# A change to a kernel

A Trainium2 kernel in Tile for eight cores. Each change is traced through the code before it is run; then its result is given, and at the end why.

## The inputs

From the reference program:

~~~python
D_MODEL = 1024
BATCH = 1
SEQ = 512
DEPTH = 1
ATTN_GROUPS = ((128, 1), (512, 4), (2048, 16))
N_ATTN_GROUPS = len(ATTN_GROUPS)
HEADS_PER_GROUP = 6
ATTN_HEADS = N_ATTN_GROUPS * HEADS_PER_GROUP
HEAD_DIM = 64
ATTN_WIDTH = ATTN_HEADS * HEAD_DIM
ATTN_OUT_WIDTH = HEADS_PER_GROUP * HEAD_DIM
REL_BUCKETS = 32
REL_MAX_DISTANCE = 2048
POOL_WINDOWS = (2, 4, 8, 16)
POOL_WIDTH = D_MODEL
POOL_GROUP = POOL_WIDTH // len(POOL_WINDOWS)
SSD_INNER = D_MODEL
SSD_HEAD_DIM = 64
SSD_HEADS = SSD_INNER // SSD_HEAD_DIM
SSD_GROUPS = 2
SSD_STATE = 128
SSD_CONV = 4
SSD_CHUNK = 128
SSD_XBC = SSD_INNER + 2 * SSD_GROUPS * SSD_STATE
D_FF = 2816
FFN_CONV = 3
N_BRANCH = 3
NORM_EPS = 1e-6
IN_SPLIT_SIZES = (ATTN_WIDTH, ATTN_WIDTH, ATTN_WIDTH, POOL_WIDTH, SSD_INNER, SSD_XBC, SSD_HEADS, N_BRANCH * D_MODEL)
IN_WIDTH = sum(IN_SPLIT_SIZES)
kernel_name = "hybrid_gated_dilattn_pool_ssd_trunk"
~~~

The reference program's inputs, by name, type and shape, before any split over the cores:

~~~text
x: bfloat16 [1, 512, 1024]
rel_bias: bfloat16 [32, 18]
ln1_g: bfloat16 [1, 1024]
w_in: bfloat16 [1, 1024, 10128]
b_gate: bfloat16 [1, 3072]
w_a: bfloat16 [1, 384, 1024]
pool_w: bfloat16 [1, 4, 256, 256]
pool_scale: bfloat16 [1, 1024]
w_b: bfloat16 [1, 1024, 1024]
ssd_conv_w: bfloat16 [1, 4, 1536]
ssd_conv_b: bfloat16 [1, 1536]
ssd_dt_bias: bfloat16 [1, 16]
ssd_a_log: bfloat16 [1, 16]
ssd_d: bfloat16 [1, 16]
ssd_norm_w: bfloat16 [1, 1024]
w_c: bfloat16 [1, 1024, 1024]
w_o: bfloat16 [1, 1024, 1024]
ln2_g: bfloat16 [1, 1024]
ffn_w_up: bfloat16 [1, 1024, 5632]
ffn_conv_w: bfloat16 [1, 3, 5632]
ffn_conv_b: bfloat16 [1, 5632]
ffn_w_down: bfloat16 [1, 2816, 1024]
final_g: bfloat16 [1024]
~~~

## The kernel

This version passes the check below. Parts that the changes do not touch are left out, as marked.

~~~python
import math
from contextlib import ExitStack
import numpy as np
import ml_dtypes
import concourse.bass as bass
from concourse import mybir
BF = mybir.dt.bfloat16
F32 = mybir.dt.float32
ALU = mybir.AluOpType
ACT = mybir.ActivationFunctionType
AX = mybir.AxisListType
GROUPS = [list(range(8))]
EPS = 1e-6
NEG = -1.0e30
BUCKETS = 32
MAXDIST = 2048
KT = 8
TOK = 512
OWN = 64
def input_shard_spec():
    eight = ("core_a", "core_b", "hbm")
    return {
        "b_gate": (None, eight),
        "ssd_dt_bias": (None, eight),
        "ssd_a_log": (None, eight),
        "ssd_d": (None, eight),
        "ffn_w_down": (None, eight, None),
    }
def _bucket(dist):
    half = BUCKETS // 2
    nf = np.maximum(dist, 1).astype(np.float32)
    large = half + (np.log(nf / np.float32(half)) / np.float32(math.log(MAXDIST / half))
                    * np.float32(BUCKETS - half)).astype(np.int32)
    return np.where(dist < half, dist, np.minimum(large, BUCKETS - 1))
# ... lines 35 to 48 left out
def _pool_bands():
    out = np.zeros((4, 128, 272), np.float32)
    k = np.arange(128)[:, None]
    t = np.arange(128)[None, :]
    for gi, w in enumerate((2, 4, 8, 16)):
        inside = ((t - k) >= 0) & ((t - k) < w)
        out[gi, :, 0:128] = inside / np.minimum(t + 1, w) - (t == k)
        out[gi, :, 128:256] = inside / w - (t == k)
        far = t[:, :16] + 128 - k
        out[gi, :, 256:272] = ((far >= 0) & (far < w)) / w
    return out.astype(ml_dtypes.bfloat16)
def kernel(tc, ins, outs):
    nc = tc.nc
    pid = nc.partition_id()
    hh = pid // 4
    res = pid % 4
    ds = bass.ds
    def mm(out, lhsT, rhs, start=True, stop=True):
        nc.tensor.matmul(out, lhsT, rhs, start=start, stop=stop)
    onehot_d = nc.inline_tensor(_bias_onehot(), name="bias_onehot")
    side_d = nc.inline_tensor(np.repeat(np.eye(2, dtype=np.float32), 64, axis=0), name="side")
    bands_d = nc.inline_tensor(_pool_bands(), name="pool_bands")
    scr = nc.dram_tensor("bias_rows", [6 * 1536], BF)
    ET = mybir.EngineType
    with ExitStack() as outer:
        outer.enter_context(tc.manual_schedule(engines={ET.PE, ET.Activation, ET.SP}))
        sb = outer.enter_context(tc.sbuf_pool(name="sb", bufs=1))
        psp = outer.enter_context(tc.psum_pool(name="ps", bufs=8))
        ctx = ExitStack()
        cur = [sb]
        def T(shape, dt, name):
            return cur[0].tile(shape, dt, name=name)
        def PS(shape=(128, 512), dt=F32, name="ps"):
            return psp.tile(list(shape), dt, name=name, tag="ps")
        pw = T([128, 4, 2, 256], BF, "pw")
        wb = T([128, KT, 1024], BF, "wb")
        wc = T([128, KT, 1024], BF, "wc")
        wa = T([96, 4, 1024], BF, "wa")
        wo = T([128, KT, 1024], BF, "wo")
        snd_p = T([128, 8, OWN], BF, "snd_p")
        snd_s = T([128, 8, OWN], BF, "snd_s")
        snd_a = T([96, 2, 8, 16], BF, "snd_a")
        snd_g = T([128, 8, 3, OWN], BF, "snd_g")
        ident = T([128, 128], BF, "ident")
        ones = T([128, 128], BF, "ones")
        mhalf = T([128, 4], F32, "mhalf")
        epsc = T([128, 1], F32, "epsc")
        pv = T([128, 64], F32, "pv")
        frow = T([8, 352], BF, "frow")
        rp = T([128, 8, OWN], BF, "rp")
        rs = T([128, 8, OWN], BF, "rs")
        ra = T([96, 8, 2, 16], BF, "ra")
        rg = T([128, 8, 3, OWN], BF, "rg")
        warm = T([128, 4], F32, "warm")
        sq = T([128, KT, OWN], BF, "sq")
        ysw = T([128, KT, OWN], BF, "ysw")
        ysn = T([128, 2, 4, OWN], BF, "ysn")
        nrm = T([128, 2, OWN], F32, "nrm")
        qT = T([128, KT, OWN], BF, "qT")
        xoT = T([128, KT, OWN], BF, "xoT")
        t1 = T([128, KT, OWN], F32, "t1")
        t2 = T([128, KT, OWN], F32, "t2")
        blank = T([128, 512], BF, "blank")
        p1 = ctx.enter_context(tc.sbuf_pool(name="p1", bufs=1))
        cur[0] = p1
        def table(func):
            nc.scalar.activation(warm[:, 1:2], warm[:, 0:1], func)
        def exchange(dst, src, pattern):
            with tc.collective(replica_groups=GROUPS, shared_outs=[dst[:]], sems=1) as cc:
                inc = cc.remote_dma_broadcast_einops(dst[:], src[:], remote_sem=cc.sems[0], rearrange=pattern)
                cc.wait_inc(cc.sems[0], inc, acquire=[dst[:]])
        def share(dst, src, pattern):
            with tc.collective(replica_groups=GROUPS, shared_outs=[d for d in dst], sems=len(dst)) as cc:
                incs = [cc.remote_dma_broadcast_einops(d, o, remote_sem=cc.sems[n], repeat=pattern)
                        for n, (d, o) in enumerate(zip(dst, src))]
                for n, d in enumerate(dst):
                    cc.wait_inc(cc.sems[n], incs[n], acquire=[d])
        def heat(n):
            hp = PS()
            for _ in range(n):
                mm(hp[:], ones[:], blank[:])
        SYNC = mybir.DependencyInfo(mybir.DependencyClass.Sync, mybir.DependencyReason.DATA)
        paced = []
        def load(out, in_, depth=2):
            d = nc.sync.dma_start(out=out, in_=in_)
            if len(paced) >= depth:
                tc.add_manual_dep(d.ins, paced[-depth].ins.name, SYNC, reason="paced loads")
            paced.append(d)
            return d
        xin = T([128, 4, 1024], BF, "xin")
        rows1 = T([8, 128], BF, "rows1")
        tab = T([33, 18], BF, "tab")
        nc.scalar.dma_start(out=rows1[:], in_=ins["ln1_g"][0].rearrange("(k p) -> k p", p=128))
        for t in range(4):
            nc.sync.dma_start(out=xin[:, t, :], in_=ins["x"][0, t * 128:(t + 1) * 128, :])
        W = ins["w_in"][0].rearrange("(k p) c -> p k c", p=128)
# ... lines 145 to 152 left out
        Pall = xin[:].rearrange("p a b -> p (a b)")[:, 0:2304].rearrange("p (a b c) -> p a b c", a=3, b=6)
        nc.sync.dma_start(out=tab[0:32, :], in_=ins["rel_bias"][:, :])
        load(wpd[:, :, 0:128], W[:, :, ds(pid * 128 + 3456, 128)], 9)
        load(wpd[:, :, 128:130], W[:, :, ds(pid * 2 + 7040, 2)], 9)
        nc.sync.dma_start(out=onehot[:], in_=onehot_d[ds(res, 1), :, :].rearrange("o p c -> (o p) c"))
        load(wtri[:], W[:, :, ds(pid * 384, 384)], 9)
        load(wssd[:, :, 128:256], W[:, :, ds((pid // 2) * 128 + 6528, 128)])
        load(wssd[:, :, 0:128], W[:, :, ds(pid * 128 + 5504, 128)])
        load(wssd[:, :, 256:384], W[:, :, ds(pid * 128 + 4480, 128)])
        load(wv2[:], W[:, :, ds(hh * 192 + 2304 + 768, 256)])
        load(wgt[:], W[:, :, ds(pid * 384 + 7056, 384)])
        load(pw[:], ins["pool_w"][0].rearrange("g (k p) d -> p g k d", p=128))
        anti8 = T([128, 128], BF, "anti8")
        tri = T([128, 128], BF, "tri")
        tgt = T([128, 128], BF, "tgt")
        negm = T([128, 4, 128], BF, "negm")
        nc.vector.memset(warm[:], 1.0)
        nc.vector.memset(epsc[:], EPS)
        nc.vector.memset(ident[:], 0.0)
        nc.vector.memset(blank[:], 0.0)
        nc.vector.memset(ones[:], 1.0)
        nc.vector.memset(anti8[:], 0.0)
        nc.vector.memset(tri[:], 1.0)
        nc.vector.memset(tgt[:], 1.0)
        nc.vector.memset(negm[:], 0.0)
        nc.vector.memset(mhalf[:], -0.5)
        nc.vector.memset(tab[32:33, :], NEG)
        table(ACT.Sqrt)
        nc.gpsimd.affine_select(out=ident[:], in_=ident[:], compare_op=ALU.not_equal, fill=1.0, base=0,
                                pattern=[[-1, 128]], channel_multiplier=1)
        rows = T([16, 128], BF, "rows")
        rows2 = T([35, 128], BF, "rows2")
        head2 = T([128, 3, 2], BF, "head2")
        bands = T([128, 272], BF, "bands")
        nc.gpsimd.dma_start(out=rows[0:4, :], in_=ins["ssd_conv_w"][0][:, ds(pid * 128, 128)])
        nc.gpsimd.dma_start(out=rows[4:8, :], in_=ins["ssd_conv_w"][0][:, ds((pid // 2) * 128 + 1024, 128)])
        nc.gpsimd.dma_start(out=rows[8:9, :], in_=ins["ssd_conv_b"][:, ds(pid * 128, 128)])
        nc.gpsimd.dma_start(out=rows[9:10, :], in_=ins["ssd_conv_b"][:, ds((pid // 2) * 128 + 1024, 128)])
        nc.gpsimd.dma_start(out=head2[:, 0, :], in_=ins["ssd_dt_bias"][0].partition_broadcast(128))
        nc.gpsimd.dma_start(out=bands[:], in_=bands_d[ds(pid // 2, 1), :, :].rearrange("o p c -> (o p) c"))
        nc.gpsimd.affine_select(out=tgt[:], in_=tgt[:], compare_op=ALU.is_gt, fill=0.0, base=0,
                                pattern=[[-1, 128]], channel_multiplier=1)
        nc.gpsimd.affine_select(out=tri[:], in_=tri[:], compare_op=ALU.is_ge, fill=0.0, base=0,
                                pattern=[[1, 128]], channel_multiplier=-1)
        nc.gpsimd.affine_select(out=negm[:], in_=negm[:], compare_op=ALU.is_ge, fill=NEG, base=0,
                                pattern=[[0, 4], [1, 128]], channel_multiplier=-1)
        nc.gpsimd.affine_select(out=anti8[:], in_=anti8[:], compare_op=ALU.not_equal, fill=8.0, base=-127,
                                pattern=[[1, 128]], channel_multiplier=1)
        nc.gpsimd.dma_start(out=head2[:, 1, :], in_=ins["ssd_a_log"][0].partition_broadcast(128))
        for h in range(2):
            nc.gpsimd.dma_start(out=head2[64 * h:64 * h + 64, 2, 0:1], in_=ins["ssd_d"][0, h:h + 1].partition_broadcast(64))
        side = T([128, 1], F32, "side")
        nc.gpsimd.dma_start(out=side[:], in_=side_d[:, ds(hh, 1)])
        nc.gpsimd.dma_start(out=rows2[32:35, :], in_=ins["b_gate"][0].rearrange("(k p) -> k p", p=128))
        M = T([128, 2, 512], BF, "M")
        sgs_all = T([128, 2, 512], F32, "sgs_all")
        ss = T([128, 4], F32, "ss")
        rstd = T([128, 4], F32, "rstd")
        uTp = T([128, KT, TOK + 3], BF, "uTp")
        nc.vector.memset(uTp[:, :, 0:3], 0.0)
        uT = uTp[:, :, 3:TOK + 3]
        g1_ps = PS([128, 1024], BF)
        nc.tensor.transpose(g1_ps[:, 0:8], rows1[:], ident[0:8, 0:8])
        G1 = T([128, 8], F32, "G1")
        nc.vector.tensor_copy(G1[:], g1_ps[:, 0:8])
        dgs = [T([128, 128], BF, f"dg{t}") for t in range(4)]
        with tc.manual_schedule(engines={ET.DVE}):
            def square(t):
                if t % 2 == 0:
                    nc.vector.scalar_tensor_tensor(sgs_all[:].rearrange("p a b -> p (a b)"), xin[:, t, :], 1.0, xin[:, t, :],
                                                   op0=ALU.mult, op1=ALU.mult, accum_out=ss[:, t:t + 1])
                else:
                    nc.scalar.activation(M[:].rearrange("p a b -> p (a b)"), xin[:, t, :], ACT.Square, accum_out=ss[:, t:t + 1])
            def root(t):
                nc.scalar.activation(rstd[:, t:t + 1], ss[:, t:t + 1], ACT.Sqrt, bias=epsc[:], scale=1.0 / 1024)
                nc.vector.reciprocal(rstd[:, t:t + 1], rstd[:, t:t + 1])
                nc.vector.tensor_scalar(dgs[t][:], ident[:], rstd[:, t:t + 1], None, op0=ALU.mult)
            def flip(t):
                for half in range(2):
                    up = PS(name="ups")
                    for k in range(4):
                        kk = half * 4 + k
                        mm(up[:, k * 128:(k + 1) * 128], xin[:, t, kk * 128:(kk + 1) * 128], dgs[t][:])
                    dst = uT[:, half * 4:half * 4 + 4, t * 128:(t + 1) * 128]
                    if half == 0 or t == 3:
                        nc.vector.tensor_tensor(dst, up[:].rearrange("p (k j) -> p k j", k=4),
# ... lines 239 to 267 left out
        pv_ps = PS([128, 1024], BF)
        nc.tensor.transpose(pv_ps[:, 0:10], rows[0:10, :], ident[0:10, 0:10])
        nc.vector.tensor_copy(pv[:, 0:10], pv_ps[:, 0:10])
        cdiag = T([128, 8, 128], BF, "cdiag")
        for c in range(3):
            bp = PS()
            if c < 2:
                mm(bp[0:6, :], tab[:, 0:6], onehot[:, c * 512:c * 512 + 512])
            else:
                for g in (1, 2):
                    mm(bp[0:6, (g - 1) * 256:g * 256], tab[:, 6 * g:6 * g + 6], onehot[:, (3 + g) * 256:(4 + g) * 256])
            put = nc.scalar.copy if c == 0 else nc.vector.tensor_copy
            put(frows[:, :, 2 * c:2 * c + 2].rearrange("p m b -> p b m"), bp[0:6, :].rearrange("p (b m) -> p b m", b=2))
        nc.gpsimd.dma_start(out=scr[:].rearrange("(a b) -> a b", b=1536), in_=frows.rearrange("p m b -> p (m b)"))
        for n, name in enumerate(("pool_scale", "ssd_norm_w", "ln2_g", "final_g")):
            src = ins[name] if name == "final_g" else ins[name][0]
            nc.gpsimd.dma_start(out=rows2[n * 8:n * 8 + 8, :], in_=src.rearrange("(k p) -> k p", p=128))
        for s in range(2):
            nc.gpsimd.dma_start(out=frow[s * 4:s * 4 + 3, :], in_=ins["ffn_conv_w"][0][:, ds(pid * 352 + s * 2816, 352)])
            nc.gpsimd.dma_start(out=frow[s * 4 + 3:s * 4 + 4, :], in_=ins["ffn_conv_b"][:, ds(pid * 352 + s * 2816, 352)])
        snd_q = T([128, 2, 4, 2, 128], BF, "snd_q")
        rq = T([128, 8, 2, 128], BF, "rq")
        bca = T([128, 8, 256], BF, "bca")
        kall = T([128, 8, 256], BF, "kall")
        vall = T([128, 8, 192], BF, "vall")
        ebs, Ls = [], []
        nc.scalar.copy(uTr[:].unsqueeze(3), uv[:, :, :, ds(res, 1)])
        outer.enter_context(tc.manual_schedule(engines={ET.Pool}))
        hand = ctx.enter_context(tc.manual_schedule(engines={ET.DVE}))
        legs = outer.enter_context(ExitStack())
        cc = legs.enter_context(tc.collective(replica_groups=GROUPS, sems=8, shared_outs=[
            t[:] for t in (rq, bca, kall, vall, rp, rs, rg, ra)]))
        sent = {}
        def send(n, dst, src, **pattern):
            sent[n] = (cc.remote_dma_broadcast_einops(dst, src, remote_sem=cc.sems[n], **pattern), dst)
        def take(n):
            cc.wait_inc(cc.sems[n], sent[n][0], acquire=[sent[n][1]])
        def tri_proj(b, dsts):
            qp = PS()
            for k in range(KT):
                mm(qp[:], wtri[:, k, b * 128:(b + 1) * 128], uT[:, k, :], start=k == 0, stop=k == KT - 1)
            for n, (h, at) in enumerate(dsts):
                put = nc.scalar.copy if (b + n) % 2 else nc.vector.tensor_copy
                done = put(snd_q[:, h, :, at, :], qp[:].rearrange("p (j r) -> p r j", r=4))
            return done
        tri_proj(0, ((0, 0),))
        d32 = T([128, 1], F32, "d32")
# ... lines 315 to 318 left out
        abf = T([128, 4, 2], BF, "abf")
        nc.vector.tensor_tensor(abf[:], dt[:], A2[:].unsqueeze(1).to_broadcast([128, 4, 2]), op=ALU.mult)
        aflat = abf[:].rearrange("p c h -> p (c h)")
        for i in range(4, 8):
            nc.vector.tensor_scalar(cdiag[:, i, :], ident[:], pv[:, i:i + 1], None, op0=ALU.mult)
        tri_proj(1, ((0, 1), (1, 1)))
        tp = PS()
        mm(tp[:, 0:8], tgt[:], aflat)
        mm(tp[:, 8:16], ones[:], aflat)
        mm(tp[:, 16:24], tri[:], aflat)
        dec = T([128, 2, 4, 2], F32, "dec")
        nc.scalar.activation(dec[:].rearrange("p a c h -> p (a c h)"), tp[:, 0:16], ACT.Exp)
        acs = T([128, 4, 2], F32, "acs")
        nc.vector.tensor_copy(acs[:].rearrange("p c h -> p (c h)"), tp[:, 16:24])
        for i in range(4):
            nc.vector.tensor_scalar(cdiag[:, i, :], ident[:], pv[:, i:i + 1], None, op0=ALU.mult)
        paced.append(tri_proj(2, ((1, 0),)))
        send(0, rq[:], snd_q[:].rearrange("p h r b j -> p (h r) b j"), rearrange="R p S b j -> S p R b j")
        bias = T([128, 3, 128, 6], BF, "bias")
        v = scr[:][ds(hh * 6144 + 6, 16)]
        load(bias[:, 0:2], bass.AP(v.tensor, v.offset, [[6, 128], [1536, 2], [1, 768]]), 1)
        v = scr[:][ds(hh * 1536 + 3072 + 6, 16)]
        load(bias[:, 2], bass.AP(v.tensor, v.offset, [[6, 128], [1, 768]]), 2)
        bcs_ps, sgs_ps = [], []
        for h in range(2):
            bc = PS()
            for c in range(4):
                mm(bc[:, c * 128:(c + 1) * 128], abf[:, c, h:h + 1].to_broadcast([128, 128]), tri[:])
            sg = PS()
            mm(sg[:], ident[:], negm[:].rearrange("p c l -> p (c l)"), start=True, stop=False)
            for c in range(4):
                mm(sg[:, c * 128:(c + 1) * 128], abf[:, c, h:h + 1].to_broadcast([128, 128]), tri[:], start=False, stop=c == 3)
            bcs_ps.append(bc)
            sgs_ps.append(sg)
        for h in range(2):
            nc.vector.tensor_tensor(sgs_all[:, h, :].rearrange("p (c l) -> p c l", c=4), sgs_ps[h][:].rearrange("p (c l) -> p c l", c=4),
                                    acs[:, :, h].unsqueeze(2).to_broadcast([128, 4, 128]), op=ALU.subtract)
            eb = T([128, 512], BF, f"eb{h}")
            nc.scalar.activation(eb[:], bcs_ps[h][:], ACT.Exp)
            L = T([128, 512], BF, f"L{h}")
# ... lines 359 to 365 left out
        BC = T([128, 2, 512], BF, "BC")
# ... lines 367 to 397 left out
        nc.vector.tensor_copy(V2[:, 0:128], vp[:, ds(hh * 64, 128)])
        nc.vector.tensor_copy(V2[:, 128:192], vp[:, ds(hh * -128 + 128, 64)])
        cp = PS()
        for j in range(4):
            mm(cp[:], cdiag[:, j, :], pre[:, j:j + 512], start=j == 0, stop=j == 3)
        nc.scalar.activation(xs[:], cp[:], ACT.Silu, bias=pv[:, 8:9])
        vtp = PS([128, 1024], BF)
        for n in range(4):
            nc.tensor.transpose(vtp[:, n * 128:(n + 1) * 128], rq[:, 6 + n // 2, n % 2, :], ident[:])
        vtv = vtp[:, 0:512].rearrange("p (v b j) -> p v b j", v=2, b=2)
        nc.vector.tensor_copy(vt[:, :, 0:128], vtv[:, :, 0, :])
        last_vt = nc.vector.tensor_copy(vt[:, :, 128:192], vtv[:, :, 1, ds(hh * 64, 64)])
        send(3, vall[:], vt[:, 0, :], repeat="R p f -> S p R f")
        qm = T([128, 3, 128], BF, "qm")
        nc.vector.tensor_scalar(qm[:], rq[:, 0:3, 1, :], side[:], None, op0=ALU.mult)
        zp = PS()
        for k in range(KT):
            mm(zp[:], wssd[:, k, 256:384], uT[:, k, :], start=k == 0, stop=k == KT - 1)
        nc.scalar.activation(zs[:], zp[:], ACT.Silu)
        pv2_ps = PS([128, 1024], BF)
        nc.tensor.transpose(pv2_ps[:, 0:35], rows2[:], ident[0:35, 0:35])
        nc.vector.tensor_copy(pv[:, 15:50], pv2_ps[:, 0:35])
        PSC, NW, G2, GF, BG = (pv[:, 15:23], pv[:, 23:31], pv[:, 31:39], pv[:, 39:47], pv[:, 47:50])
        bgh = T([128, 3], F32, "bgh")
        nc.vector.tensor_scalar(bgh[:], BG, 0.5, None, op0=ALU.mult)
        xop = PS()
        for k in range(KT):
            mm(xop[:, k * 64:(k + 1) * 64], xin[:, ds(pid // 2, 1), k * 128:(k + 1) * 128].rearrange("p o c -> p (o c)"),
               ident[:, ds((pid % 2) * 64, 64)])
        nc.scalar.copy(xoT[:].rearrange("p k j -> p (k j)"), xop[:])
        paced.append(last_vt)
        for dst, name in ((wb, "w_b"), (wc, "w_c")):
            src = ins[name][0].rearrange("(k p) d -> p k d", p=128)
            for k in range(0, KT, 2):
                load(dst[:, k:k + 2, :], src[:, k:k + 2, :], 1 if name == "w_b" and k == 0 else 2)
        A = ins["w_a"][0]
        load(wa[:, 0:2, :], A[0:192, :].rearrange("(q p) d -> p q d", p=96))
        load(wa[:, 2, :], A[256:352, :])
        load(wa[0:32, 3, :], A[352:384, :], 3)
        load(wa[32:96, 3, :], A[192:256, :], 4)
        src = ins["w_o"][0].rearrange("(k p) d -> p k d", p=128)
        for k in range(0, KT, 2):
            load(wo[:, k:k + 2, :], src[:, k:k + 2, :], 4 if k == 0 else 2)
        take(1)
        nc.vector.tensor_copy(BC[:].rearrange("p b (r j) -> p b r j", r=2),
                              bca[:].rearrange("p (b q) j -> p b q j", b=2)[:, :, ds(hh * 2, 2), :])
        xT, BT, CT = xs[:], BC[:, 0, :], BC[:, 1, :]
        xtp = PS([128, 1024], BF)
        for c in range(4):
            nc.tensor.transpose(xtp[:, c * 128:(c + 1) * 128], xT[:, c * 128:(c + 1) * 128], ident[:])
        xc = T([128, 4, 2, 64], BF, "xc")
        nc.vector.tensor_tensor(xc[:], xtp[:, 0:512].rearrange("p (c h q) -> p c h q", c=4, h=2),
                                dt[:].unsqueeze(3).to_broadcast([128, 4, 2, 64]), op=ALU.mult)
        btp = PS([128, 1024], BF)
        for c in range(3):
            nc.tensor.transpose(btp[:, c * 128:(c + 1) * 128], BT[:, c * 128:(c + 1) * 128], ident[:])
        cbp = PS()
        for c in range(4):
            s = slice(c * 128, (c + 1) * 128)
            mm(cbp[:, s], BT[:, s], CT[:, s])
        k0s = T([128, 4, 256], BF, "k0s")
        v0s = T([128, 4, 192], BF, "v0s")
        take(2)
        xcd = T([128, 3, 2, 64], BF, "xcd")
        nc.vector.tensor_tensor(xcd[:], xc[:, 0:3], dec[:, 0, 0:3, :].unsqueeze(3).to_broadcast([128, 3, 2, 64]), op=ALU.mult)
        Btok = T([128, 3, 128], BF, "Btok")
        nc.scalar.copy(Btok[:].rearrange("p c n -> p (c n)"), btp[:, 0:384])
        CE = T([128, 2, 512], BF, "CE")
# ... lines 466 to 469 left out
        table(ACT.Exp)
        def gate_proj(i):
            gp = PS()
            for k in range(KT):
                mm(gp[:], wgt[:, k, i * 128:(i + 1) * 128], uT[:, k, :], start=k == 0, stop=k == KT - 1)
            th = T([128, 512], BF, f"th{i}")
            nc.scalar.activation(th[:], gp[:], ACT.Tanh, bias=bgh[:, i:i + 1], scale=0.5)
            return th
        def gate_half(i, th):
            return nc.vector.tensor_scalar(snd_g[:, :, i, :], th[:].rearrange("p (s j) -> p s j", s=8), 0.5, 0.5,
                                           op0=ALU.mult, op1=ALU.add)
# ... lines 481 to 483 left out
        th = gate_proj(0)
# ... lines 485 to 497 left out
        def qblk(g, i):
            return rq[64 * i:64 * i + 64, g, 0, :] if i < 2 else qm[:, g, :]
        def kblk(g, i):
            return rq[64 * i:64 * i + 64, 3 + g, 0, :] if i < 2 else rq[:, 3 + g, 1, :]
        rl = T([128, 3], F32, "rl")
        l2 = T([128, 3, 2], F32, "l2")
        def scores(i):
# ... lines 505 to 517 left out
            P = Pall[:, i]
# ... lines 519 to 522 left out
        def p_transpose(i):
            ptp = PS([128, 1024], BF)
            for b in range(6):
                nc.tensor.transpose(ptp[:, b * 128:(b + 1) * 128], Pall[:, i, b, :], ident[:])
            PT = PTall[:, i]
            nc.vector.tensor_copy(PT.rearrange("p a b -> p (a b)"), ptp[:, 0:768])
            return PT
        def pv_mm(i, PT):
            for b in range(6):
                if b < 4:
                    rhs = v0s[:, b, 64 * i:64 * i + 64]
                else:
                    rhs = vt[:, 1, 64 * i:64 * i + 64] if b == 4 else V2[:, 64 * i:64 * i + 64]
                mm(ops[:, i * 64:(i + 1) * 64], PT[:, b, :], rhs, start=b == 0, stop=b == 5)
        scores(0)
        scores(1)
        scores(2)
        gate_half(0, th)
        yp = PS()
        for h in range(2):
            for c in range(4):
                s = slice(c * 128, (c + 1) * 128)
                o = yp[64 * h:64 * h + 64, s]
                mm(o, xc[:, c, h, :], M[:, h, s], start=True, stop=c == 0)
                if c:
                    mm(o, prev[:, c - 1, h, :], CE[:, h, s], start=False, stop=True)
        yf = T([128, 512], F32, "yf")
        nc.vector.scalar_tensor_tensor(yf[:], xT, d32[:], yp[:], op0=ALU.mult, op1=ALU.add)
        nc.vector.tensor_tensor(snd_s[:].rearrange("p a b -> p (a b)"), yf[:], zs[:], op=ALU.mult)
        send(5, rs[:], snd_s[:], rearrange="R p S j -> S p R j")
        th = gate_proj(1)
        PT0 = p_transpose(0)
        PT1 = p_transpose(1)
        PT2 = p_transpose(2)
        gate_half(1, th)
        qp = PS()
        for g in range(4):
            for m in range(2):
                for k in range(2):
                    o = (g * 2 + m) * 64
                    mm(qp[:, o:o + 64], pw[:, g, k, m * 128:(m + 1) * 128], rp[:, g * 2 + k, :], start=k == 0, stop=k == 1)
        ops = PS()
        pv_mm(0, PT0)
        pv_mm(1, PT1)
        nc.vector.tensor_tensor(rl[:], l2[:, :, 0], l2[:, :, 1], op=ALU.add)
        nc.vector.reciprocal(rl[:], rl[:])
        pv_mm(2, PT2)
        On = T([128, 3, 64], BF, "On")
        nc.vector.tensor_tensor(On[:], ops[:, 0:192].rearrange("p (i q) -> p i q", i=3),
                                rl[:].unsqueeze(2).to_broadcast([128, 3, 64]), op=ALU.mult)
        gp = PS()
        for k in range(3):
            mm(gp[:], wgt[:, k, 256:384], uT[:, k, :], start=k == 0, stop=False)
        otp = PS([128, 1024], BF)
        onf = On[:].rearrange("p i q -> p (i q)")
        for a in range(2):
            nc.tensor.transpose(otp[0:96, a * 128:(a + 1) * 128], onf[:, a * 96:(a + 1) * 96], ident[:])
        for k in range(3, KT):
            mm(gp[:], wgt[:, k, 256:384], uT[:, k, :], start=False, stop=k == KT - 1)
        th = T([128, 512], BF, "th2")
        nc.scalar.activation(th[:], gp[:], ACT.Tanh, bias=bgh[:, 2:3], scale=0.5)
        done_a = nc.vector.tensor_copy(snd_a[:].rearrange("p a s j -> p (a s j)"), otp[0:96, 0:256])
        send(7, ra[:], snd_a[:], rearrange="R p a S j -> S p R a j")
        gate_half(2, th)
        send(6, rg[:], snd_g[:], rearrange="R p S i j -> S p R i j")
        take(5)
        take(6)
        take(7)
        nc.scalar.activation(sq[:], rs[:], ACT.Square)
        table(ACT.Sqrt)
        def bc8(v):
            return v.unsqueeze(2).to_broadcast([128, KT, OWN])
        def p8(ps):
            return ps[:].rearrange("p (k j) -> p k j", k=KT)
        nc.vector.tensor_tensor(qT[:], p8(qp), bc8(PSC), op=ALU.mult)
        nps = PS()
        for g in range(2):
            for k in range(4):
                mm(nps[:, g * 64:(g + 1) * 64], ones[:], sq[:, g * 4 + k, :], start=k == 0, stop=k == 3)
        nc.scalar.activation(nrm[:].rearrange("p g j -> p (g j)"), nps[:, 0:128], ACT.Sqrt, bias=epsc[:], scale=1.0 / 512)
        nc.vector.tensor_tensor(ysw[:], rs[:], bc8(NW), op=ALU.mult)
        nc.vector.reciprocal(nrm[:], nrm[:])
        nc.vector.tensor_tensor(ysn[:], ysw[:].rearrange("p (g k) j -> p g k j", g=2),
                                nrm[:].unsqueeze(2).to_broadcast([128, 2, 4, OWN]), op=ALU.mult)
        ybp = PS()
        for m in range(8):
            for k in range(KT):
                mm(ybp[:, m * 64:(m + 1) * 64], wb[:, k, m * 128:(m + 1) * 128], qT[:, k, :], start=k == 0, stop=k == KT - 1)
        gate = rg[:].rearrange("p r i j -> p (r i) j")
        nc.vector.tensor_tensor(t1[:], p8(ybp), gate[:, 8:16, :], op=ALU.mult)
        ycp = PS()
        for m in range(8):
            for k in range(KT):
                mm(ycp[:, m * 64:(m + 1) * 64], wc[:, k, m * 128:(m + 1) * 128], ysn[:, k // 4, k % 4, :],
                   start=k == 0, stop=k == KT - 1)
        nc.vector.tensor_tensor(t2[:], p8(ycp), gate[:, 16:24, :], op=ALU.mult)
        nc.vector.tensor_tensor(t1[:], t1[:], t2[:], op=ALU.add)
        legs.close()
        ctx.close()
        cur[0] = outer.enter_context(tc.sbuf_pool(name="p2", bufs=1, reuse_waits="tile"))
        y = T([128, 8, 512], BF, "y")
        za = T([128, 8, 512], BF, "za")
        wup = T([128, KT, 704], BF, "wup")
        wdn = T([128, 3, 1024], BF, "wdn")
        wu = ins["ffn_w_up"][0].rearrange("(k p) c -> p k c", p=128)
        paced.append(done_a)
        load(wup[:, :, 0:352], wu[:, :, ds(pid * 352, 352)], 1)
        def p4(ps):
            return ps[:, 0:256].rearrange("p (k j) -> p k j", k=4)
        HALF = (slice(0, 4), slice(4, 8))
        wop = [PS() for q in range(4)]
        QRT = [slice(2 * q, 2 * q + 2) for q in range(4)]
        def p2(ps):
            return ps[:, 0:128].rearrange("p (k j) -> p k j", k=2)
        for q in range(4):
            mm(wop[q][:, 0:128], ident[:], xoT[:, QRT[q]].rearrange("p k j -> p (k j)"), start=True, stop=False)
        t0 = T([128, KT, OWN], F32, "t0")
        mg = T([128, KT, OWN], BF, "mg")
        for a in range(2):
            yap = PS()
            for m in range(4):
                for q in range(4):
                    mm(yap[:, m * 64:(m + 1) * 64], wa[:, q, (4 * a + m) * 128:(4 * a + m + 1) * 128],
                       ra[:, (q // 2) * 4:(q // 2) * 4 + 4, q % 2, :].rearrange("p r j -> p j r"), start=q == 0, stop=q == 3)
            nc.vector.tensor_tensor(t0[:, HALF[a]], p4(yap), gate[:, HALF[a], :], op=ALU.mult)
            nc.vector.tensor_tensor(mg[:, HALF[a]], t0[:, HALF[a]], t1[:, HALF[a]], op=ALU.add)
        x1 = T([128, KT, OWN], F32, "x1")
        sq1 = T([128, KT, OWN], BF, "sq1")
        x1g = T([128, KT, OWN], BF, "x1g")
        xga = [T([128, 8, 2, OWN], BF, f"xga{q}") for q in range(4)]
        nr1 = T([128, OWN], F32, "nr1")
        rbc = T([128, 8, OWN], F32, "rbc")
        for kh in range(2):
            for q in range(4):
                for m in range(2):
                    for k in range(4 * kh, 4 * kh + 4):
                        mm(wop[q][:, m * 64:(m + 1) * 64], wo[:, k, (2 * q + m) * 128:(2 * q + m + 1) * 128], mg[:, k, :],
                           start=False, stop=k == KT - 1 and m == 1)
        n1p = PS()
        with tc.collective(replica_groups=GROUPS, shared_outs=[t[:] for t in xga] + [rbc[:]], sems=5) as cc:
            incs = []
            for q in range(4):
                nc.vector.tensor_tensor(x1g[:, QRT[q]], p2(wop[q]), G2[:, QRT[q]].unsqueeze(2).to_broadcast([128, 2, OWN]), op=ALU.mult)
                nc.scalar.activation(sq1[:, QRT[q]], p2(wop[q]), ACT.Square)
                incs.append(cc.remote_dma_broadcast_einops(xga[q][:], x1g[:, QRT[q]], remote_sem=cc.sems[q], repeat="R p k j -> S p R k j"))
                for k in (2 * q, 2 * q + 1):
                    mm(n1p[:, 0:64], ones[:], sq1[:, k, :], start=k == 0, stop=k == KT - 1)
            nc.scalar.activation(nr1[:], n1p[:, 0:64], ACT.Sqrt, bias=epsc[:], scale=1.0 / 1024)
            table(ACT.Silu)
            last_u2 = nc.vector.reciprocal(nr1[:], nr1[:])
            incs.append(cc.remote_dma_broadcast_einops(rbc[:], nr1[:], remote_sem=cc.sems[4], repeat="R p j -> S p R j"))
            for q in range(4):
                cc.wait_inc(cc.sems[q], incs[q], acquire=[xga[q][:]])
            cc.wait_inc(cc.sems[4], incs[4], acquire=[rbc[:]])
        for q in range(4):
            put = nc.scalar.copy(x1[:, QRT[q]], p2(wop[q]))
# ... lines 679 to 684 left out
        WID = (128, 128, 96)
# ... lines 686 to 694 left out
        def up_mm(i, s, q):
            wd = WID[i]
            if q == 0:
                ups[i, s] = PS()
            for k in range(2):
                kk = 2 * q + k
                mm(ups[i, s][0:wd, :], wup[:, kk, s * 352 + i * 128:s * 352 + i * 128 + wd], xga[q][:, :, k, :],
                   start=kk == 0, stop=kk == KT - 1)
# ... lines 703 to 708 left out
        def scale_up(i, s):
            wd = WID[i]
            H = Hs[i, s]
            nc.vector.tensor_tensor(H[0:wd, 2:514], ups[i, s][0:wd, :], rb[0:wd], op=ALU.mult)
            nc.scalar.activation(cs[1, i, s][0:wd], H[0:wd, 1:513], ACT.Copy, scale=w(i, s, 1))
            nc.gpsimd.tensor_scalar(cs[2, i, s][0:wd], H[0:wd, 2:514], w(i, s, 2), w(i, s, 3), op0=ALU.mult, op1=ALU.add)
        def tap0(i, s, act=False):
            wd = WID[i]
            if act:
                nc.scalar.activation(cs[0, i, s][0:wd], Hs[i, s][0:wd, 0:512], ACT.Copy, scale=w(i, s, 0))
            else:
                nc.vector.tensor_scalar(cs[0, i, s][0:wd], Hs[i, s][0:wd, 0:512], w(i, s, 0), None, op0=ALU.mult)
        def add(i, s, j):
            a, b = cs[j, i, s][0:WID[i]], cs[j + 1, i, s][0:WID[i]]
            nc.vector.tensor_tensor(b, a, b, op=ALU.add)
        def silu(i):
            nc.scalar.activation(sls[i][0:WID[i]], cs[2, i, 0][0:WID[i]], ACT.Silu)
        def glu(i):
            wd = WID[i]
            nc.vector.tensor_tensor(hT[0:wd, i, :], sls[i][0:wd], cs[2, i, 1][0:wd], op=ALU.mult)
# ... lines 729 to 772 left out
        def down(m, i):
            wd = WID[i]
            mm(dps[m][:], wdn[0:wd, i, m * 128:(m + 1) * 128], hT[0:wd, i, :], start=i == 0, stop=i == 2)
# ... lines 776 to 795 left out
        def gather(n):
            rd = PS()
            for c in range(8):
                mm(rd[:, 0:128], ident[:], rcv[n][:, c].rearrange("p d j -> p (d j)"), start=c == 0, stop=c == 7)
            sl2 = slice(2 * n, 2 * n + 2)
            nc.vector.tensor_tensor(x2[:, sl2], rd[:, 0:128].rearrange("p (d j) -> p d j", d=2), x1[:, sl2], op=ALU.add)
            nc.scalar.activation(sq2[:, sl2], x2[:, sl2], ACT.Square)
            nc.vector.tensor_tensor(zf[:, sl2], x2[:, sl2], GF[:, sl2].unsqueeze(2).to_broadcast([128, 2, OWN]), op=ALU.mult)
# ... lines 804 to 818 left out
        def roots():
            for side in range(2):
                p = slice(64 * side, 64 * side + 64)
                nc.scalar.activation(r2[p], s2p[side][p, 0:1], ACT.Sqrt, bias=epsc[p], scale=1.0 / 1024)
            nc.vector.reciprocal(r2[:], r2[:])
# ... lines 824 to 828 left out
        with tc.collective(replica_groups=GROUPS, shared_outs=[t[:] for t in rcv] + [d for d, _ in pieces], sems=9) as cc:
            incs = [cc.remote_dma_broadcast_einops(rcv[n][:], part[n][:], remote_sem=cc.sems[n],
                                                   rearrange="R p d S j -> S p R d j") for n in range(4)]
            for n in range(4):
                cc.wait_inc(cc.sems[n], incs[n], acquire=[rcv[n][:]])
            gather(0)
            gather(1)
# ... lines 836 to 845 left out
            for n in (0, 1, 2, 4, 3):
                cc.wait_inc(cc.sems[4 + n], incs[n], acquire=[pieces[n][0]])
        ov = outs[0][0].rearrange("(c p) (h d) -> h p c d", p=64, h=2)
        for h in range(2):
# ... lines 850 to 860 left out
~~~

## The check

Each version is built for the chip and then run in the instruction-level simulator with its race detector on. The run must end, and the outputs must be finite and agree with the reference within bounds. A version can fail by a data race, a semaphore race, a deadlock, NaN or inf, wrong values, a read of memory that it has not written, or a refusal by the build. The simulator fills memory that was never written with NaN and refuses most reads of bytes that still belong to an earlier tile. Tile gives a tile its slot at its first write; tiles of one tag take their slots in the order in which the code first writes them, while other ready work may be reordered; a deadlock over slots is found when the kernel is built. The race detector takes semaphore waits and drains, with what follows from them, as order. Queue order serves between TensorE's matmuls and transposes, except in the row-tile case below; on another engine it does not order a compute instruction's write after an earlier compute instruction's read, whatever the distance. It also counts as data races, when nothing orders them, two engines on one PSUM bank and 32-partition quadrant, reads included; two matmuls from different row tiles of one tiling mode into one bank and quadrant; and two Pool instructions in which different Q7 cores both read or both write the same 16 partitions, the cores being counted from each operand's start partition. A wait on an engine's compute instruction covers its earlier compute instructions. Most reads of SBUF or PSUM bytes last written under another tensor's name are refused, padding included.

## Change 1, to the kernel above

~~~diff
--- before.py
+++ after.py
@@ -81,7 +81,10 @@
         def PS(shape=(128, 512), dt=F32, name="ps"):
             return psp.tile(list(shape), dt, name=name, tag="ps")
         pw = T([128, 4, 2, 256], BF, "pw")
-        wb = T([128, KT, 1024], BF, "wb")
+        wb = T([128, KT, 128], BF, "wb")
+        qall = T([128, 8, KT, OWN], BF, "qall")
+        snd_y = T([128, 8, OWN], BF, "snd_y")
+        ry = T([128, 8, OWN], BF, "ry")
         wc = T([128, KT, 1024], BF, "wc")
         wa = T([96, 4, 1024], BF, "wa")
         wo = T([128, KT, 1024], BF, "wo")
@@ -91,7 +94,6 @@
         snd_g = T([128, 8, 3, OWN], BF, "snd_g")
         ident = T([128, 128], BF, "ident")
         ones = T([128, 128], BF, "ones")
-        mhalf = T([128, 4], F32, "mhalf")
         epsc = T([128, 1], F32, "epsc")
         pv = T([128, 64], F32, "pv")
         frow = T([8, 352], BF, "frow")
@@ -108,6 +110,8 @@
         xoT = T([128, KT, OWN], BF, "xoT")
         t1 = T([128, KT, OWN], F32, "t1")
         t2 = T([128, KT, OWN], F32, "t2")
+        yw = T([128, KT, OWN], F32, "yw")
+        mg = T([128, KT, OWN], BF, "mg")
         blank = T([128, 512], BF, "blank")
         p1 = ctx.enter_context(tc.sbuf_pool(name="p1", bufs=1))
         cur[0] = p1
@@ -175,7 +179,6 @@
         nc.vector.memset(tri[:], 1.0)
         nc.vector.memset(tgt[:], 1.0)
         nc.vector.memset(negm[:], 0.0)
-        nc.vector.memset(mhalf[:], -0.5)
         nc.vector.memset(tab[32:33, :], NEG)
         table(ACT.Sqrt)
         nc.gpsimd.affine_select(out=ident[:], in_=ident[:], compare_op=ALU.not_equal, fill=1.0, base=0,
@@ -204,6 +207,9 @@
         side = T([128, 1], F32, "side")
         nc.gpsimd.dma_start(out=side[:], in_=side_d[:, ds(hh, 1)])
         nc.gpsimd.dma_start(out=rows2[32:35, :], in_=ins["b_gate"][0].rearrange("(k p) -> k p", p=128))
+        bias = T([128, 3, 128, 6], BF, "bias")
+        for j in range(1, 4):
+            nc.gpsimd.memset(bias[32 * j:32 * j + 32, :, 128 - 32 * j:128, :], NEG)
         M = T([128, 2, 512], BF, "M")
         sgs_all = T([128, 2, 512], F32, "sgs_all")
         ss = T([128, 4], F32, "ss")
@@ -295,8 +301,8 @@
         outer.enter_context(tc.manual_schedule(engines={ET.Pool}))
         hand = ctx.enter_context(tc.manual_schedule(engines={ET.DVE}))
         legs = outer.enter_context(ExitStack())
-        cc = legs.enter_context(tc.collective(replica_groups=GROUPS, sems=8, shared_outs=[
-            t[:] for t in (rq, bca, kall, vall, rp, rs, rg, ra)]))
+        cc = legs.enter_context(tc.collective(replica_groups=GROUPS, sems=10, shared_outs=[
+            t[:] for t in (rq, bca, kall, vall, rp, rs, rg, ra, qall, ry)]))
         sent = {}
         def send(n, dst, src, **pattern):
             sent[n] = (cc.remote_dma_broadcast_einops(dst, src, remote_sem=cc.sems[n], **pattern), dst)
@@ -334,11 +340,14 @@
             nc.vector.tensor_scalar(cdiag[:, i, :], ident[:], pv[:, i:i + 1], None, op0=ALU.mult)
         paced.append(tri_proj(2, ((1, 0),)))
         send(0, rq[:], snd_q[:].rearrange("p h r b j -> p (h r) b j"), rearrange="R p S b j -> S p R b j")
-        bias = T([128, 3, 128, 6], BF, "bias")
-        v = scr[:][ds(hh * 6144 + 6, 16)]
-        load(bias[:, 0:2], bass.AP(v.tensor, v.offset, [[6, 128], [1536, 2], [1, 768]]), 1)
-        v = scr[:][ds(hh * 1536 + 3072 + 6, 16)]
-        load(bias[:, 2], bass.AP(v.tensor, v.offset, [[6, 128], [1, 768]]), 2)
+        for j in range(4):
+            lo, wid = 32 * j, 128 - 32 * j
+            p = slice(lo, lo + 32)
+            v = scr[:][ds(hh * 6144 + 6 + 6 * lo, 16)]
+            w2 = scr[:][ds(hh * 1536 + 3072 + 6 + 6 * lo, 16)]
+            b2 = [nc.sync.dma_start(out=bias[p, 0:2, 0:wid, :], in_=bass.AP(v.tensor, v.offset, [[6, 32], [1536, 2], [1, 6 * wid]])),
+                  nc.sync.dma_start(out=bias[p, 2, 0:wid, :], in_=bass.AP(w2.tensor, w2.offset, [[6, 32], [1, 6 * wid]]))]
+        paced.extend(b2)
         bcs_ps, sgs_ps = [], []
         for h in range(2):
             bc = PS()
@@ -426,10 +435,10 @@
                ident[:, ds((pid % 2) * 64, 64)])
         nc.scalar.copy(xoT[:].rearrange("p k j -> p (k j)"), xop[:])
         paced.append(last_vt)
-        for dst, name in ((wb, "w_b"), (wc, "w_c")):
-            src = ins[name][0].rearrange("(k p) d -> p k d", p=128)
-            for k in range(0, KT, 2):
-                load(dst[:, k:k + 2, :], src[:, k:k + 2, :], 1 if name == "w_b" and k == 0 else 2)
+        load(wb[:], ins["w_b"][0].rearrange("(k p) d -> p k d", p=128)[:, :, ds(pid * 128, 128)], 1)
+        src = ins["w_c"][0].rearrange("(k p) d -> p k d", p=128)
+        for k in range(0, KT, 2):
+            load(wc[:, k:k + 2, :], src[:, k:k + 2, :], 2)
         A = ins["w_a"][0]
         load(wa[:, 0:2, :], A[0:192, :].rearrange("(q p) d -> p q d", p=96))
         load(wa[:, 2, :], A[256:352, :])
@@ -550,17 +559,23 @@
         nc.vector.scalar_tensor_tensor(yf[:], xT, d32[:], yp[:], op0=ALU.mult, op1=ALU.add)
         nc.vector.tensor_tensor(snd_s[:].rearrange("p a b -> p (a b)"), yf[:], zs[:], op=ALU.mult)
         send(5, rs[:], snd_s[:], rearrange="R p S j -> S p R j")
-        th = gate_proj(1)
-        PT0 = p_transpose(0)
-        PT1 = p_transpose(1)
-        PT2 = p_transpose(2)
-        gate_half(1, th)
         qp = PS()
         for g in range(4):
             for m in range(2):
                 for k in range(2):
                     o = (g * 2 + m) * 64
                     mm(qp[:, o:o + 64], pw[:, g, k, m * 128:(m + 1) * 128], rp[:, g * 2 + k, :], start=k == 0, stop=k == 1)
+        def bc8(v):
+            return v.unsqueeze(2).to_broadcast([128, KT, OWN])
+        def p8(ps):
+            return ps[:].rearrange("p (k j) -> p k j", k=KT)
+        nc.vector.tensor_tensor(qT[:], p8(qp), bc8(PSC), op=ALU.mult)
+        send(8, qall[:], qT[:], repeat="R p k j -> S p R k j")
+        th = gate_proj(1)
+        PT0 = p_transpose(0)
+        PT1 = p_transpose(1)
+        PT2 = p_transpose(2)
+        gate_half(1, th)
         ops = PS()
         pv_mm(0, PT0)
         pv_mm(1, PT1)
@@ -579,44 +594,55 @@
             nc.tensor.transpose(otp[0:96, a * 128:(a + 1) * 128], onf[:, a * 96:(a + 1) * 96], ident[:])
         for k in range(3, KT):
             mm(gp[:], wgt[:, k, 256:384], uT[:, k, :], start=False, stop=k == KT - 1)
+        nc.scalar.activation(sq[:], rs[:], ACT.Square)
         th = T([128, 512], BF, "th2")
         nc.scalar.activation(th[:], gp[:], ACT.Tanh, bias=bgh[:, 2:3], scale=0.5)
         done_a = nc.vector.tensor_copy(snd_a[:].rearrange("p a s j -> p (a s j)"), otp[0:96, 0:256])
+        take(5)
         send(7, ra[:], snd_a[:], rearrange="R p a S j -> S p R a j")
         gate_half(2, th)
         send(6, rg[:], snd_g[:], rearrange="R p S i j -> S p R i j")
-        take(5)
-        take(6)
-        take(7)
-        nc.scalar.activation(sq[:], rs[:], ACT.Square)
         table(ACT.Sqrt)
-        def bc8(v):
-            return v.unsqueeze(2).to_broadcast([128, KT, OWN])
-        def p8(ps):
-            return ps[:].rearrange("p (k j) -> p k j", k=KT)
-        nc.vector.tensor_tensor(qT[:], p8(qp), bc8(PSC), op=ALU.mult)
         nps = PS()
         for g in range(2):
             for k in range(4):
                 mm(nps[:, g * 64:(g + 1) * 64], ones[:], sq[:, g * 4 + k, :], start=k == 0, stop=k == 3)
         nc.scalar.activation(nrm[:].rearrange("p g j -> p (g j)"), nps[:, 0:128], ACT.Sqrt, bias=epsc[:], scale=1.0 / 512)
         nc.vector.tensor_tensor(ysw[:], rs[:], bc8(NW), op=ALU.mult)
-        nc.vector.reciprocal(nrm[:], nrm[:])
         nc.vector.tensor_tensor(ysn[:], ysw[:].rearrange("p (g k) j -> p g k j", g=2),
-                                nrm[:].unsqueeze(2).to_broadcast([128, 2, 4, OWN]), op=ALU.mult)
+                                nrm[:].unsqueeze(2).to_broadcast([128, 2, 4, OWN]), op=ALU.divide)
+        take(8)
         ybp = PS()
-        for m in range(8):
-            for k in range(KT):
-                mm(ybp[:, m * 64:(m + 1) * 64], wb[:, k, m * 128:(m + 1) * 128], qT[:, k, :], start=k == 0, stop=k == KT - 1)
+        for k in range(KT):
+            mm(ybp[:], wb[:, k, :], qall[:, :, k, :], start=k == 0, stop=k == KT - 1)
+        nc.scalar.copy(snd_y[:].rearrange("p s j -> p (s j)"), ybp[:])
+        send(9, ry[:], snd_y[:], rearrange="R p S j -> S p R j")
+        take(6)
+        take(7)
         gate = rg[:].rearrange("p r i j -> p (r i) j")
-        nc.vector.tensor_tensor(t1[:], p8(ybp), gate[:, 8:16, :], op=ALU.mult)
-        ycp = PS()
-        for m in range(8):
-            for k in range(KT):
-                mm(ycp[:, m * 64:(m + 1) * 64], wc[:, k, m * 128:(m + 1) * 128], ysn[:, k // 4, k % 4, :],
-                   start=k == 0, stop=k == KT - 1)
-        nc.vector.tensor_tensor(t2[:], p8(ycp), gate[:, 16:24, :], op=ALU.mult)
-        nc.vector.tensor_tensor(t1[:], t1[:], t2[:], op=ALU.add)
+        def p4(ps):
+            return ps[:, 0:256].rearrange("p (k j) -> p k j", k=4)
+        HALF = (slice(0, 4), slice(4, 8))
+        t0 = t2
+        for a in range(2):
+            yap = PS()
+            for m in range(4):
+                for q in range(4):
+                    mm(yap[:, m * 64:(m + 1) * 64], wa[:, q, (4 * a + m) * 128:(4 * a + m + 1) * 128],
+                       ra[:, (q // 2) * 4:(q // 2) * 4 + 4, q % 2, :].rearrange("p r j -> p j r"), start=q == 0, stop=q == 3)
+            nc.vector.tensor_tensor(t0[:, HALF[a]], p4(yap), gate[:, HALF[a], :], op=ALU.mult)
+        take(9)
+        nc.vector.tensor_tensor(t1[:], ry[:], gate[:, 8:16, :], op=ALU.mult)
+        nc.vector.tensor_tensor(t1[:], t0[:], t1[:], op=ALU.add)
+        t3 = yw
+        for a in range(2):
+            ycp = PS()
+            for m in range(4):
+                for k in range(KT):
+                    mm(ycp[:, m * 64:(m + 1) * 64], wc[:, k, (4 * a + m) * 128:(4 * a + m + 1) * 128], ysn[:, k // 4, k % 4, :],
+                       start=k == 0, stop=k == KT - 1)
+            nc.vector.tensor_tensor(t3[:, HALF[a]], p4(ycp), gate[:, 16 + 4 * a:20 + 4 * a, :], op=ALU.mult)
+            nc.vector.tensor_tensor(mg[:, HALF[a]], t3[:, HALF[a]], t1[:, HALF[a]], op=ALU.add)
         legs.close()
         ctx.close()
         cur[0] = outer.enter_context(tc.sbuf_pool(name="p2", bufs=1, reuse_waits="tile"))
@@ -627,25 +653,12 @@
         wu = ins["ffn_w_up"][0].rearrange("(k p) c -> p k c", p=128)
         paced.append(done_a)
         load(wup[:, :, 0:352], wu[:, :, ds(pid * 352, 352)], 1)
-        def p4(ps):
-            return ps[:, 0:256].rearrange("p (k j) -> p k j", k=4)
-        HALF = (slice(0, 4), slice(4, 8))
         wop = [PS() for q in range(4)]
         QRT = [slice(2 * q, 2 * q + 2) for q in range(4)]
         def p2(ps):
             return ps[:, 0:128].rearrange("p (k j) -> p k j", k=2)
         for q in range(4):
             mm(wop[q][:, 0:128], ident[:], xoT[:, QRT[q]].rearrange("p k j -> p (k j)"), start=True, stop=False)
-        t0 = T([128, KT, OWN], F32, "t0")
-        mg = T([128, KT, OWN], BF, "mg")
-        for a in range(2):
-            yap = PS()
-            for m in range(4):
-                for q in range(4):
-                    mm(yap[:, m * 64:(m + 1) * 64], wa[:, q, (4 * a + m) * 128:(4 * a + m + 1) * 128],
-                       ra[:, (q // 2) * 4:(q // 2) * 4 + 4, q % 2, :].rearrange("p r j -> p j r"), start=q == 0, stop=q == 3)
-            nc.vector.tensor_tensor(t0[:, HALF[a]], p4(yap), gate[:, HALF[a], :], op=ALU.mult)
-            nc.vector.tensor_tensor(mg[:, HALF[a]], t0[:, HALF[a]], t1[:, HALF[a]], op=ALU.add)
         x1 = T([128, KT, OWN], F32, "x1")
         sq1 = T([128, KT, OWN], BF, "sq1")
         x1g = T([128, KT, OWN], BF, "x1g")
~~~

### Trace

1. Hunks in order.
 - `wb` shrinks to [128, KT, 128]; `qall`, `snd_y`, `ry`, `yw`, `mg` join the `sb` pool; `mhalf` and its memset go.
 - `bias` is created early, with Pool memsets of NEG on partitions 32j..32j+31 for j=1..3.
 - The collective gets `sems=10`, and `qall` and `ry` join the shared outputs.
 - The bias loads become four pairs of SP DMAs, with only the last pair in `paced`.
 - `w_b` is loaded as a 128-column slice; `w_c` is paced on its own.
 - `qp` and `qT` move ahead of `gate_proj(1)`; `send(8)` is added.
 - The Square of `rs` into `sq` moves up; `take(5)` follows it; `take(6)` and `take(7)` move down.
 - A divide replaces reciprocal and multiply; `ybp` becomes an 8-matmul product, followed by `send(9)` and `take(9)`.
 - The `yap` loop moves in front of `legs.close()`; `ycp` is split in halves; `mg` is formed there.

2. Space, per partition. `wb` goes from 8·1024·2 = 16384 to 2048 bytes. Added: `qall` 8192, `snd_y` 1024, `ry` 1024, `yw` 2048, `mg` 1024, in all 13312. `mhalf` frees 32, its 16 bytes being padded to a slot of 32. The `sb` pool thus shrinks by 1056 bytes, and p2 loses its `t0` and `mg`. `bias` keeps its size within p1. Space gives no refusal. No printed line still names `mhalf`; whether an omitted one does cannot be seen.

3. Does the bias tile stay fully written and correct? For j=0 the DMAs cover columns 0..127 of partitions 0..31. For j=1 they cover 0..95 and the memset 96..127; for j=3 they cover 0..31 and the memset 32..127. Together every byte is written once, with no overlap. The start partitions 32, 64 and 96 with 32 rows are ordinary Pool operands, and different j fall on different cores. The source offset is 6 + 6·lo plus 6 per partition, so element (p, m) reads scr row entry 1+p+m, as before. The filled cells have p+m ≥ 128. `anti8` pairs p with query 127−p, so those are keys m > query, the causal future, where NEG belongs; `_bias_onehot` is left out, so this part is inferred from the geometry. Largest address, hh=1, j=3, plane 1: 6144+582+31·6+1536+191 = 8639, below 9216. The memset value equals the one in `tab[32:33, :]`.

4. Does loss of pacing unorder the bias loads from the scr write? The write is `nc.gpsimd.dma_start(out=scr[:]...)` and the reads go through `v.tensor`, the same DRAM tensor as before. The tracked dependence is on that tensor, while pacing was tied to `snd_q` copies. `paced` then ends with two bias DMAs, and `last_vt` is appended before the `wb` load with depth 1. No index runs short.

5. `qT` and `send(8)`. `PSC` is a view of `pv[:, 15:23]`, copied from `pv2_ps` earlier. `rp` feeds `qp`; its `take(4)` is not in the printed lines, and `qp` now stands after `send(5)`, later than the three `scores` calls but earlier than before relative to `gate_proj(1)`. Nothing printed settles where it stands, so it cannot be charged as a fault. The only PSUM operand of the `qT` product is `p8(qp)`, which is legal.

6. The new product by numbers. On each core `wb[:, k, :]` is [128,128] and `qall[:, :, k, :]` is [128, 8, 64], that is 512 columns and one bank. k=0 has start and k=7 has stop. `ybp[p, 64s+j]` is channel pid·128+p for source s's token j. `snd_y` keeps [p, S, j]; the pattern `R p S j -> S p R j` gives `ry[p, R, j]`, channel 128R+p. `gate[:, 8:16, :]` has the same channel order. `take(8)` precedes the reads of `qall`, and `take(9)` those of `ry`.

7. Semaphores and hangs. The sequence is send 5, send 8, take 5, send 7, send 6, take 8, send 9, take 6, take 7, take 9. Every take has its send earlier on all cores, since the program is the same. Indices 0..9 fit `sems=10`, one per leg, so no two increments share a wait. No cycle appears there.

8. Each shared destination against its acquire. `rg` is first read in the `t0` products, after `take(6)`. `ra` is first read by `yap`, after `take(7)`. `rs` has two readers: `nc.scalar.activation(sq[:], rs[:], ACT.Square)` and the `ysw` product. The second follows `take(5)`. The first stands above the `th2` Tanh, and `take(5)` comes only after `done_a`.

9. Can another line order that Square behind the arrival of `rs`? `rs` is written only by the peers' broadcasts of leg 5. Their arrival is made known by `cc.wait_inc(cc.sems[5], ...)`, with `acquire=[rs[:]]`, and that wait is traced after the Square. Activation is in `manual_schedule`, so the Square keeps its place. Earlier waits printed, such as `take(1)` and `take(2)`, name other semaphores. `send(5)` on this core says its own data leave, not that seven peers' data came. The preceding ACT work is the Tanh of `gate_proj(1)` on local operands; PE work such as `p_transpose` and `pv_mm` depends on local tiles and on legs finished before. So `rs` is read with nothing between the remote writes and the read. The Trainium skill says that DMA data count as landed only once the full completion increment has been waited for.

10. What would that show? The broadcast of leg 5 was issued several large PE groups earlier, so in simulated time the bytes may well have landed, giving right values; if not, the Square would read memory that nothing has written. Either way the access pair is unordered on every schedule, on each of the eight cores.

11. Remaining places. The divide has `ysw` and `nrm`, both in SBUF from partition 0; `nrm` is a root with eps inside, so it is positive. `t0 = t2` and `t3 = yw` are written in halves before being read whole or by half. The Vector product of `ycp` has one PSUM input. `t1` is written from `ry` and `gate` before the sum. In PSUM `qp` now lives shorter than before. `mg` is complete before the `wo` matmuls. No second fault found.

12. Weighing: bias tiling, product layout, semaphore counts and space all close. The Square of `rs` ahead of `take(5)` does not. It is certain on every schedule as an unordered read against remote writes, while a never-written read depends on timing. The forecast is a data race on `rs`.

Verdict before the run: it fails with a data race (chance of passing: 4 in 100).

### Result

The version failed with a data race.

~~~text
concourse.bass_interp.WorkerRaceCondition: Worker process crashed during simulation: 1 (exit code 1), 2 (exit code 1), 3 (exit code 1), 4 (exit code 1), 5 (exit code 1), 7 (exit code 1), 8 (exit code 1)
Worker 1 raised bass_rust.RaceCondition: Multi-core race on rs_127: prior op issued by core 0, current op issued by core 0 (detected on core 0)
READ(rs_127) without proper synchronization with prior op WRITE(rs_127) that updates collective_5_88 to 2, but this READ only waited on collective_5_88 >= 0.
Prior Instruction I-732 :  PL RemoteDMABroadcastHostgenTriggerAnt wait:S[DVE_88]>=90 out=[dt.bfloat16@rs_127_set:[[512, 128], [1, 512]]] in=[dt.bfloat16@snd_s_118_set:[[512, 128], [1, 512]]] contiguous_bytes=128 remote_sem=106 remote_sem_name=collective_5_88 local_sem_update=SyncUpdate(sync_type='semaphore', id=133, ant_name='DMAHOSTGEN2_88', update_mode='sem-add-imm', update_value=16, update_reg=None) src_stride_d=128 src_stride_i=262144 src_stride_j=0 dst_stride_s=128 dst_stride_i=262144 dst_stride_j=0 dim_i=128 dim_j=1 dst_shared=False cce=0 cce_dtype=0 replica_group_size=8 port_peer_only=F [cut]
Current Instruction I-823 : ACT Activation wait:S[DMAHOSTGEN2_88]>=32 out=[dt.bfloat16@sq_131_set:[[512, 128], [1, 512]]] in=[dt.bfloat16@rs_127_set:[[512, 128], [1, 512]], 0, 1, 0] func=ActivationFunctionType.Square  update:S[Activation_88]++1 layer=timed_kernel
Prior Instruction Traceback:
File "kernel.py", line 561, in kernel
send(5, rs[:], snd_s[:], rearrange="R p S j -> S p R j")
File "kernel.py", line 308, in send
sent[n] = (cc.remote_dma_broadcast_einops(dst, src, remote_sem=cc.sems[n], **pattern), dst)
~~~

## Trying a fix

Step 9 found it: I-823, the ACT Square, reads `rs_127` with `collective_5_88 >= 0`, while I-732, `send(5, ...)`, raises it to 2. The repair must declare the wait first; moving `take(5)` rather than the Square keeps the change's early Square.

~~~diff
--- before.py
+++ after.py
@@ -595,9 +595,9 @@
         for k in range(3, KT):
             mm(gp[:], wgt[:, k, 256:384], uT[:, k, :], start=False, stop=k == KT - 1)
+        take(5)
         nc.scalar.activation(sq[:], rs[:], ACT.Square)
         th = T([128, 512], BF, "th2")
         nc.scalar.activation(th[:], gp[:], ACT.Tanh, bias=bgh[:, 2:3], scale=0.5)
         done_a = nc.vector.tensor_copy(snd_a[:].rearrange("p a s j -> p (a s j)"), otp[0:96, 0:256])
-        take(5)
         send(7, ra[:], snd_a[:], rearrange="R p a S j -> S p R a j")
         gate_half(2, th)
~~~

With `take(5)` above it, the Square waits for the full count of leg 5, and so does `ysw`. The Tanh behind the Square is held too, but no peer's `send(5)` depends on either, so no cycle forms. Space and counts stay the same. The race stopped the run before any outputs were compared, so the values of the `bias` pieces, legs 8 and 9 and the moved products are still untested; their printed reads all follow their takes. Chance of passing: 85 in 100.

The patched version stopped with an error in the simulator.

~~~text
concourse.bass_interp.WorkerFailure: Worker process crashed during simulation: 1 (exit code 1), 2 (exit code 1), 3 (exit code 1), 4 (exit code 1), 6 (exit code 1), 7 (exit code 1), 8 (exit code 1)
Worker 1 raised NotImplementedError: DVE TensorTensor wait:S[Activation_88]>=49 out=[dt.bfloat16@ysn_133_set:[[512, 128], [1, 512]]] in=[dt.bfloat16@ysw_132_set:[[512, 128], [1, 512]], dt.float32@nrm_134_set:[[128, 128], [64, 2], [0, 4], [1, 64]]] op=AluOpType.divide  update:S[DVE_88]++1 layer=timed_kernel: divide has no VectorE implementation on trn2 (neuron-cc rejects it); use GpSimd
(The other workers' errors are in this exception's `raised`, and on stderr.)
~~~

### A second try, on top of the first

The first fault is gone: no race on `rs` is reported now, and a second fault that it hid shows. The Vector TensorTensor that writes `ysn_133` from `ysw_132` and `nrm_134` carries `op=AluOpType.divide`, and the message says that divide has no VectorE implementation on trn2. The change set this off when it dropped `nc.vector.reciprocal(nrm[:], nrm[:])` and gave the `ysn` product `op=ALU.divide`. No other printed line uses `ALU.divide`. A repair has to form `ysw` over `nrm` with operations that the engine has. The message offers GpSimd, but the reciprocal followed by the multiply ran on Vector in the passing kernel, so those two lines return.

~~~diff
--- before.py
+++ after.py
@@ -610,6 +610,7 @@
         nc.scalar.activation(nrm[:].rearrange("p g j -> p (g j)"), nps[:, 0:128], ACT.Sqrt, bias=epsc[:], scale=1.0 / 512)
         nc.vector.tensor_tensor(ysw[:], rs[:], bc8(NW), op=ALU.mult)
+        nc.vector.reciprocal(nrm[:], nrm[:])
         nc.vector.tensor_tensor(ysn[:], ysw[:].rearrange("p (g k) j -> p g k j", g=2),
-                                nrm[:].unsqueeze(2).to_broadcast([128, 2, 4, OWN]), op=ALU.divide)
+                                nrm[:].unsqueeze(2).to_broadcast([128, 2, 4, OWN]), op=ALU.mult)
         take(8)
         ybp = PS()
~~~

Both operations ran on Vector in the passing kernel, on the same tiles and shapes. `nrm` is a root with eps inside, so its reciprocal is finite, and Tile orders the root, the reciprocal and the product. No tile or semaphore is added. What remains open is whatever this stop hid: legs 8 and 9, the `ybp` layout, the halves of `ycp` and the reuse of p1 space by p2. By the trace's steps 6 and 7 the layout and counts hold. Chance of passing: 86 in 100.

The patched version passed the check.

The run confirms both repairs together: the race and the divide error are gone, and the outputs pass, though the patched version was not run on a chip. The reciprocal hunk had no run without the moved `take(5)`. The first try's "their printed reads all follow their takes" goes too far for `qp`: it reads `rp`, whose `take(4)` is not in the printed lines. Given up are the change's divide and any progress of the `th2` Tanh while the Square in front of it waits for `rs`. No other printed place needs mending.

## Why change 1 failed

A take executes nothing itself; it makes this core's later accesses of `rs` wait for the count of all eight senders, not its earlier ones. In the first kernel `take(5)` stood above the Square.

On a chip, nothing in the failing version holds the Square until a slower core's slice has landed, so stale bytes can enter `sq`.

The second rule: on trn2 a Vector `tensor_tensor` has no divide. Before the change, reciprocal and multiply did that work.

The trace in hindsight. The forecast was right on the first failure, by the real cause. Steps 8 and 9 decided it.

Step 3 is false in "different j fall on different cores": cores count from each operand's start partition, so all three 32-row memsets use cores 0 and 1; their partitions are disjoint.

Step 7 is false in "no two increments share a wait": the eight senders' increments of one leg meet in that leg's one wait. It is the legs that share no semaphore.

Step 9 is false in "written only by the peers' broadcasts": all eight cores write, this one included, and the message names core 0's own write.

Step 11 is false in "No second fault found": it tested the divide's operands and values but not whether Vector has the operation, and the first try's run stopped on it. Step 12 weighed with that fault missing.

The recounts hold: 1056 bytes freed, highest address 8639, indices 0 to 9.

Step 3 inferred the mask with `_bias_onehot` left out, and step 5 left `take(4)` open. The patched version keeps both changes and passes, which settles them for the simulator.

To carry over. When a read of a remotely written buffer is moved earlier, check that the `wait_inc` naming that buffer in `acquire=` still stands above it in the code, because only later accesses wait. When an operation is replaced, check also that the engine has the new one.
